# Interleaved weight-unit order for the first two output-projection pairs of the fox mixer, with earlier filler slots and a moved weight split

A Trainium2 kernel in raw Bass, reviewed for correctness before it was run.

## The reference

~~~python
import math
import jax, jax.numpy as jnp
from jax import lax
import numpy as np
D_MODEL = 1024
BATCH = 1
SEQ = 512
DEPTH = 2
CHUNK = 64
N_MIXERS = 3
N_FOX = len(range(0, DEPTH, N_MIXERS))
N_SWA = len(range(1, DEPTH, N_MIXERS))
N_RWKV = len(range(2, DEPTH, N_MIXERS))
HEAD_DIM = 64
FOX_HEADS = D_MODEL // HEAD_DIM
FOX_QBLOCK = 128
SWA_Q_HEADS = D_MODEL // HEAD_DIM
SWA_GROUP = 8
SWA_KV_HEADS = SWA_Q_HEADS // SWA_GROUP
SWA_WINDOW = 128
SWA_BAND = SWA_WINDOW // CHUNK
SWA_QKV = (SWA_Q_HEADS + 2 * SWA_KV_HEADS) * HEAD_DIM
RWKV_HEADS = D_MODEL // HEAD_DIM
RWKV_DECAY_LORA = 64
RWKV_A_LORA = 64
RWKV_GATE_LORA = 128
RWKV_GN_EPS = 64e-5
D_FF = 2816
RMS_EPS = 1e-6
kernel_name = "hybrid_fox_swa_rwkv7_macaron"
F32 = jnp.float32
def rms_norm(x, g):
    xf = x.astype(F32)
    y = xf * lax.rsqrt(jnp.mean(xf * xf, axis=-1, keepdims=True) + RMS_EPS)
    return (y * g.astype(F32)).astype(x.dtype)
def swiglu(x, w_in, w_out):
    gate, up = jnp.split(x @ w_in, 2, axis=-1)
    return (jax.nn.silu(gate) * up) @ w_out
def fox_mixer(x, w_in, b_f, w_o):
    B, T, D = x.shape
    H, Dh, QB = FOX_HEADS, HEAD_DIM, FOX_QBLOCK
    proj = x @ w_in
    q, k, v, f_logit = jnp.split(proj, [D, 2 * D, 3 * D], axis=-1)
    to_heads = lambda t: t.reshape(B, T, H, Dh).transpose(0, 2, 1, 3)
    q, k, v = to_heads(q), to_heads(k), to_heads(v)
    log_f = jax.nn.log_sigmoid((f_logit + b_f).astype(F32))
    c = jnp.cumsum(log_f, axis=1).transpose(0, 2, 1)
    nb = T // QB
    q_blocks = q.reshape(B, H, nb, QB, Dh).transpose(2, 0, 1, 3, 4)
    c_blocks = c.reshape(B, H, nb, QB).transpose(2, 0, 1, 3)
    q_pos = jnp.arange(T).reshape(nb, QB)
    k_pos = jnp.arange(T)
    scale = HEAD_DIM ** -0.5
    def block(args):
        qb, cb, pb = args
        s = jnp.einsum('bhqd,bhkd->bhqk', qb, k, preferred_element_type=F32) * scale
        s = s + cb[..., None] - c[:, :, None, :]
        s = jnp.where(pb[:, None] >= k_pos[None, :], s, -jnp.inf)
        p = jax.nn.softmax(s, axis=-1)
        return jnp.einsum('bhqk,bhkd->bhqd', p.astype(v.dtype), v)
    o = lax.map(block, (q_blocks, c_blocks, q_pos))
    o = o.transpose(1, 0, 3, 2, 4).reshape(B, T, D)
    return (o @ w_o).astype(x.dtype)
def swa_mixer(x, w_in, b_in, sinks, w_o):
    B, T, D = x.shape
    Hkv, G, Dh = SWA_KV_HEADS, SWA_GROUP, HEAD_DIM
    proj = x @ w_in + b_in
    q, k, v = jnp.split(proj, [SWA_Q_HEADS * Dh, (SWA_Q_HEADS + Hkv) * Dh], axis=-1)
    nc = T // CHUNK
    q = q.reshape(B, nc, CHUNK, Hkv, G, Dh)
    k = k.reshape(B, nc, CHUNK, Hkv, Dh)
    v = v.reshape(B, nc, CHUNK, Hkv, Dh)
    def band(t):
        padded = jnp.pad(t, ((0, 0), (SWA_BAND - 1, 0), (0, 0), (0, 0), (0, 0)))
        return jnp.concatenate([padded[:, j:j + nc] for j in range(SWA_BAND)], axis=2)
    kb, vb = band(k), band(v)
    key_chunk = (jnp.arange(nc)[:, None] + (jnp.arange(SWA_BAND * CHUNK) // CHUNK)[None, :]
                 - (SWA_BAND - 1))
    valid = (key_chunk >= 0)[None, :, None, None, None, :]
    s = jnp.einsum('bnqhgd,bnkhd->bnhgqk', q, kb, preferred_element_type=F32) * (Dh ** -0.5)
    s = jnp.where(valid, s, -jnp.inf)
    sink = sinks.astype(F32).reshape(Hkv, G)[None, None, :, :, None, None]
    m = jnp.maximum(jnp.max(s, axis=-1, keepdims=True), sink)
    p = jnp.exp(s - m)
    p = p / (jnp.sum(p, axis=-1, keepdims=True) + jnp.exp(sink - m))
    o = jnp.einsum('bnhgqk,bnkhd->bnqhgd', p.astype(vb.dtype), vb).reshape(B, T, D)
    return (o @ w_o).astype(x.dtype)
def rwkv7_mixer(x, mu, w_rkv, w0, w1, w2, a0, a1, a2, g1, g2, k_k, k_a, r_k, gn_w, gn_b, w_o):
    B, T, D = x.shape
    H, N = RWKV_HEADS, HEAD_DIM
    xx = jnp.pad(x, ((0, 0), (1, 0), (0, 0)))[:, :-1] - x
    mix = lambda i: x + xx * mu[i]
    xrkv = jnp.stack([mix(0), mix(1), mix(2)])
    r, k, v = jnp.einsum('pbtd,pde->pbte', xrkv, w_rkv)
    xw, xa, xg = mix(3), mix(4), mix(5)
    w_log = -jax.nn.softplus(-(w0 + jnp.tanh(xw @ w1) @ w2).astype(F32)) - 0.5
    decay = jnp.exp(-jnp.exp(w_log))
    a = jax.nn.sigmoid((a0 + (xa @ a1) @ a2).astype(F32))
    g = jax.nn.sigmoid(xg @ g1) @ g2
    r, k, v = r.astype(F32), k.astype(F32), v.astype(F32)
    kk = (k * k_k.astype(F32)).reshape(B, T, H, N)
    kk = kk / jnp.maximum(jnp.sqrt(jnp.sum(kk * kk, axis=-1, keepdims=True)), 1e-12)
    k = k * (1.0 + (a - 1.0) * k_a.astype(F32))
    heads = lambda t: t.reshape(B, T, H, N)
    rh, kh, vh, ah, wh = heads(r), heads(k), heads(v), heads(a), heads(decay)
    a_vec, b_vec = -kk, kk * ah
    to_time = lambda t: jnp.moveaxis(t, 1, 0)
    def step(S, inp):
        rt, wt, kt, vt, at, bt = inp
        sa = jnp.einsum('bhvk,bhk->bhv', S, at)
        S = S * wt[:, :, None, :] + sa[..., None] * bt[:, :, None, :] + vt[..., None] * kt[:, :, None, :]
        return S, jnp.einsum('bhvk,bhk->bhv', S, rt)
    S0 = jnp.zeros((B, H, N, N), F32)
    _, y = lax.scan(step, S0, tuple(to_time(t) for t in (rh, wh, kh, vh, a_vec, b_vec)))
    y = jnp.moveaxis(y, 0, 1)
    mean = jnp.mean(y, axis=-1, keepdims=True)
    var = jnp.mean(jnp.square(y - mean), axis=-1, keepdims=True)
    y = (y - mean) * lax.rsqrt(var + RWKV_GN_EPS)
    y = y * gn_w.astype(F32).reshape(H, N) + gn_b.astype(F32).reshape(H, N)
    y = y + jnp.sum(rh * kh * r_k.astype(F32), axis=-1, keepdims=True) * vh
    y = y.reshape(B, T, D).astype(x.dtype) * g
    return (y @ w_o).astype(x.dtype)
def setup_inputs(seed: int = 0) -> dict:
    key = jax.random.key(seed)
    ks = iter(jax.random.split(key, 32))
    nrm = lambda shape, s: jax.random.normal(next(ks), shape, F32) * s
    uni = lambda shape, lo, hi: jax.random.uniform(next(ks), shape, F32, lo, hi)
    D, H = D_MODEL, FOX_HEADS
    return {
        "x": nrm((BATCH, SEQ, D), 1.0),
        "norm_g": 1.0 + nrm((DEPTH, 3, D), 0.02),
        "ffn_w_in": nrm((DEPTH, 2, D, 2 * D_FF), D ** -0.5),
        "ffn_w_out": nrm((DEPTH, 2, D_FF, D), D_FF ** -0.5),
        "fox_w_in": nrm((N_FOX, D, 3 * D + H), D ** -0.5),
        "fox_b_f": uni((N_FOX, H), 1.0, 4.0),
        "fox_w_o": nrm((N_FOX, D, D), D ** -0.5),
        "swa_w_in": nrm((N_SWA, D, SWA_QKV), D ** -0.5),
        "swa_b_in": nrm((N_SWA, SWA_QKV), 0.02),
        "swa_sinks": nrm((N_SWA, SWA_Q_HEADS), 1.0),
        "swa_w_o": nrm((N_SWA, D, D), D ** -0.5),
        "rwkv_mu": uni((N_RWKV, 6, D), 0.0, 1.0),
        "rwkv_w_rkv": nrm((N_RWKV, 3, D, D), D ** -0.5),
        "rwkv_w0": uni((N_RWKV, D), -6.0, -1.0),
        "rwkv_w1": nrm((N_RWKV, D, RWKV_DECAY_LORA), 0.1 * D ** -0.5),
        "rwkv_w2": nrm((N_RWKV, RWKV_DECAY_LORA, D), 0.1 * RWKV_DECAY_LORA ** -0.5),
        "rwkv_a0": nrm((N_RWKV, D), 0.1),
        "rwkv_a1": nrm((N_RWKV, D, RWKV_A_LORA), D ** -0.5),
        "rwkv_a2": nrm((N_RWKV, RWKV_A_LORA, D), 0.5 * RWKV_A_LORA ** -0.5),
        "rwkv_g1": nrm((N_RWKV, D, RWKV_GATE_LORA), D ** -0.5),
        "rwkv_g2": nrm((N_RWKV, RWKV_GATE_LORA, D), RWKV_GATE_LORA ** -0.5),
        "rwkv_k_k": 0.85 + nrm((N_RWKV, D), 0.05),
        "rwkv_k_a": 1.0 + nrm((N_RWKV, D), 0.05),
        "rwkv_r_k": nrm((N_RWKV, RWKV_HEADS, HEAD_DIM), 0.1),
        "rwkv_gn_w": 1.0 + nrm((N_RWKV, D), 0.02),
        "rwkv_gn_b": nrm((N_RWKV, D), 0.02),
        "rwkv_w_o": nrm((N_RWKV, D, D), D ** -0.5),
        "final_g": 1.0 + nrm((D,), 0.02),
    }
def reference(x, norm_g, ffn_w_in, ffn_w_out, fox_w_in, fox_b_f, fox_w_o,
              swa_w_in, swa_b_in, swa_sinks, swa_w_o,
              rwkv_mu, rwkv_w_rkv, rwkv_w0, rwkv_w1, rwkv_w2, rwkv_a0, rwkv_a1, rwkv_a2,
              rwkv_g1, rwkv_g2, rwkv_k_k, rwkv_k_a, rwkv_r_k, rwkv_gn_w, rwkv_gn_b, rwkv_w_o,
              final_g):
    h = x
    for i in range(DEPTH):
        kind, j = i % N_MIXERS, i // N_MIXERS
        h = h + 0.5 * swiglu(rms_norm(h, norm_g[i, 0]), ffn_w_in[i, 0], ffn_w_out[i, 0])
        u = rms_norm(h, norm_g[i, 1])
        if kind == 0:
            m = fox_mixer(u, fox_w_in[j], fox_b_f[j], fox_w_o[j])
        elif kind == 1:
            m = swa_mixer(u, swa_w_in[j], swa_b_in[j], swa_sinks[j], swa_w_o[j])
        else:
            m = rwkv7_mixer(u, rwkv_mu[j], rwkv_w_rkv[j], rwkv_w0[j], rwkv_w1[j], rwkv_w2[j],
                            rwkv_a0[j], rwkv_a1[j], rwkv_a2[j], rwkv_g1[j], rwkv_g2[j],
                            rwkv_k_k[j], rwkv_k_a[j], rwkv_r_k[j], rwkv_gn_w[j], rwkv_gn_b[j],
                            rwkv_w_o[j])
        h = h + m
        h = h + 0.5 * swiglu(rms_norm(h, norm_g[i, 2]), ffn_w_in[i, 1], ffn_w_out[i, 1])
    return rms_norm(h, final_g)
_drawn_inputs = setup_inputs
def setup_inputs(seed=0):
    import zlib
    import numpy as np
    out = dict(_drawn_inputs(seed))
    spreads = {}
    factors = {'norm_g': 2.794, 'swa_b_in': 3.353, 'swa_sinks': 8.0, 'final_g': 3.119}
    for name, (base, spread) in spreads.items():
        noise = np.random.default_rng([zlib.crc32(name.encode()), seed]).standard_normal(out[name].shape)
        drawn = base * np.exp(spread * noise) if base else spread * noise
        out[name] = __import__('jax').numpy.asarray(drawn.astype(out[name].dtype))
    for name, factor in factors.items():
        out[name] = (out[name] * factor).astype(out[name].dtype)
    return out
~~~

## The kernel before

This version passed the check below.

Parts that the change does not touch are left out, as marked.

~~~python
from contextlib import ExitStack
import numpy as np
import concourse.bass as bass
from concourse import mybir
F32 = mybir.dt.float32
F32R = mybir.dt.float32r
BF16 = mybir.dt.bfloat16
ALU = mybir.AluOpType
ACT = mybir.ActivationFunctionType
AX_X = mybir.AxisListType.X
P = 128
SEQ = 512
D = 1024
DFF = 2816
HEADS = 16
DH = 64
KV_HEADS = 2
TB = SEQ // P
KB = D // P
FB = DFF // P
PAIRS = HEADS // 2
RMS_EPS = 1e-6
QSCALE = DH ** -0.5
MASKED = -1e30
RAW = 4
SPLIT = 2
UNIT = 1024
LOOK = SPLIT
IN_BODIES = FB // 2
IN_UNITS = 4
OUT_KBS = [range(3 * u, 3 * u + 3) for u in range(6)] + [range(18, 20), range(20, 22)]
OUT_COLS = 3 * 256
OUT_BODIES = 2
WO_KBS = [range(0, 4), range(4, 8)]
WARM = 7
FIRST_ORDER = (0, 2, 1, 3)
FIRST_AT = (11264, 10240)
LAST_PAIR = (KB // 2 - 1) * len(OUT_KBS)
FFN_UNITS = IN_BODIES * IN_UNITS + (KB // 2) * len(OUT_KBS)
WO_UNITS = (KB // 2) * len(WO_KBS)
V_UNITS = 8
FOX_UNITS = 1 + V_UNITS + 2 * PAIRS + WO_UNITS
SWA_UNITS = 2 + PAIRS + WO_UNITS
FFN_BASE = [0, FFN_UNITS + FOX_UNITS, 2 * FFN_UNITS + FOX_UNITS, 3 * FFN_UNITS + FOX_UNITS + SWA_UNITS]
MIX_BASE = [FFN_UNITS, 3 * FFN_UNITS + FOX_UNITS]
FOX_BASE, SWA_BASE = MIX_BASE
FOX_KEYS = [(i + 1) * P for i in range(TB)]
FOX_BANK = [2, 2, 3, 4]
FOX_BANK_AT = [0, P, 0, 0]
FOX_P_AT = [sum(FOX_KEYS[:i]) for i in range(TB)]
CHUNK = 64
CHUNKS = SEQ // CHUNK
HALF = CHUNKS // 2
GROUP_PAIRS = PAIRS // KV_HEADS
ORDER = (3, 2, 0, 1)
def build(nc, x, gains, ffn_in, ffn_out, mix_w, fox_b, swa_bq, swa_bk, swa_bv, sinks, y):
    ctx = ExitStack()
    with ctx:
        def sb(name, shape, dt=F32):
            return ctx.enter_context(nc.sbuf_tensor(name, shape, dt))
        def sem(name):
            return ctx.enter_context(nc.semaphore(name))
# ... lines 63 to 67 left out
        V_AT, O_AT, PT_AT, K_AT, Q_AT = 0, 4096, 8192, 9216, 10240
        FOX_Q_AT = [[9216, 9216], [9728, 10240]]
        FOX_K_AT = [10752, 11264]
# ... lines 71 to 109 left out
        bank = [ctx.enter_context(nc.psum_tensor(f"bank{b}", [P, 512], F32)) for b in range(8)]
# ... lines 111 to 228 left out
        VS_AT = V_AT + SEQ
# ... lines 230 to 237 left out
        def _(sp):
# ... lines 239 to 241 left out
            def load_small():
# ... lines 243 to 246 left out
                for par in range(2):
                    sp.dma_start(sink[64 * par:64 * par + 64, :], sinks[par:par + 1, :].to_broadcast([64, PAIRS]))\
                      .then_inc(small_loaded, 16)
            def load(slot, src, cols, wait=None):
                if wait is not None:
                    sp.wait_ge(w_ready, wait)
                sp.dma_start(raw[:, slot, 0:cols], src).then_inc(raw_loaded[slot], 16)
            def load_ffn(f):
                base = FFN_BASE[f]
# ... lines 256 to 258 left out
                def load_first():
                    x_tokens = x.rearrange("(t p) d -> p t d", p=P)
                    sp.dma_start(raw[:, 0, 0:512], ffn_in[0, 0, 0][:, 0:512]).then_inc(raw_begun, 16)
                    sp.dma_start(x_piece(0)[:, :, 0:P], x_tokens[:, :, 0:P]).then_inc(x_begun, 16)
                    sp.dma_start(raw[:, 0, 512:UNIT], ffn_in[0, 0, 0][:, 512:UNIT]).then_inc(raw_loaded[0], 16)
                    sp.dma_start(x_piece(0)[:, :, P:2 * P], x_tokens[:, :, P:2 * P]).then_inc(x_loaded[0], 16)
                    for n in range(1, IN_UNITS):
# ... lines 266 to 275 left out
                with sp.Fori(0, (KB // 2) * len(OUT_KBS) // RAW) as i:
                    for r in range(RAW):
                        load((out + r) % RAW, ffn_out[f, i, r], OUT_COLS, out + 4 * i + r - RAW + 1)
            def load_mixer(base, first, units):
                for n in range(units):
                    load((base + n) % RAW, mix_w[first + n], UNIT, base + n - RAW + 1)
# ... lines 282 to 364 left out
        def _(pe):
            def products(out, pairs, first, last):
                n = 3 * len(pairs)
                k = 0
# ... lines 369 to 388 left out
            def row_sums(nn):
                pe.wait_ge(diag_ready, nn + 1)
                pe.matmul(bank[5][:, :], ones[:, :], diag[:, :], start=True, stop=True).then_inc(row_sum, 1)
            def turn_x(m):
                if m == 0:
# ... lines 394 to 453 left out
            def ffn(f, nn):
                base = FFN_BASE[f]
                def in_body(i):
                    peeled = type(i) is int
                    for r in range(IN_UNITS):
                        slot = (base + r) % SPLIT
                        pe.wait_ge(w_ready, base + 4 * i + r + 1)
                        if not peeled and r == 0:
                            pe.wait_ge(gate_scaled, FB * f + 2 * i)
                        if not peeled and r == 2:
                            pe.wait_ge(up_scaled, FB * f + 2 * i)
                        for q in range(4):
                            kb = 4 * (r % 2) + q
                            if peeled and r < 2:
                                pe.wait_ge(u_ready, 8 * nn + kb + 1)
                            for c in range(2):
# ... lines 470 to 472 left out
                        mm.then_inc(unit_used, 1)
                        if peeled and r == 1:
                            token_sums(nn, 5)
                        if peeled and r == 2:
                            row_sums(nn)
                if f == 0:
                    first_body()
                else:
                    in_body(0)
                with pe.Fori(1, IN_BODIES) as i:
                    in_body(i)
                pe.wait_ge(a_ready, FB * (f + 1) - 4)
                out_stage(base + IN_BODIES * IN_UNITS, nn + 1, OUT_KBS, 0, final_wait=FB * (f + 1), last=f == 3)
            def out_pair(n, m, ready, per_pair):
                for k, kbs in enumerate(WO_KBS):
                    at = n + len(WO_KBS) * m + k
                    for q, kb in enumerate(kbs):
                        if q == 0:
                            pe.wait_ge(w_ready, at + 1)
                        if m < 2:
                            pe.wait_ge(ready, per_pair * (kb + 1))
                        for c in range(2):
                            a = q * 256 + c * P
                            o_at = O_AT + kb * SEQ
                            mm = products(bank[2 * m + c][:, :], [(w(at % SPLIT, a, a + P), wide(o_at, o_at + SEQ))],
                                          kb == 0, kb == KB - 1)
                        if q == len(kbs) - 1:
                            mm.then_inc(unit_used, 1)
                        yield
            def first_out_pairs(n, order, free, ready, per_pair, scores_read):
                pair_0, pair_1 = (out_pair(n, m, ready, per_pair) for m in range(2))
                pe.wait_ge(*free)
                for k, m in enumerate(order):
                    if m and 1 not in order[:k]:
                        pe.wait_ge(*scores_read)
                    next(pair_1 if m else pair_0)
                    yield
                next(pair_1)
                for _ in pair_0:
                    pass
                for _ in pair_1:
                    pass
            def mixer_out_stage(n, nn, fill, ready, per_pair):
                for _ in fill:
                    pass
                pe.wait_ge(h_ready, 8 * nn)
                for m in range(2, KB // 2):
                    for _ in out_pair(n, m, ready, per_pair):
                        pass
            def out_stage(base, nn, kbs, at, final_wait=None, last=False):
                units = 2 * len(kbs)
                def body(i, count=units):
                    for r in range(count):
                        mp, k = divmod(r, len(kbs))
                        slot = (base + r) % SPLIT
                        pe.wait_ge(w_ready, base + units * i + r + 1)
                        if k == 0:
                            pe.wait_ge(h_ready, 8 * nn + 4 * i + 2 * mp - 2)
                        if final_wait is not None:
                            if r == len(kbs) - 2:
                                pe.wait_ge(a_ready, final_wait)
# ... lines 534 to 627 left out
            def fox(nn):
# ... lines 629 to 660 left out
                def score(t, i):
# ... lines 662 to 668 left out
                    pe.matmul(out[:, nk - P:nk], ident_bf[:, :], causal[:, :],
                              start=False, stop=True).then_inc(scored, 1)
                def turn(t, kb):
                    at = TB * t + kb
# ... lines 673 to 680 left out
                def value(t, kb):
                    at = TB * t + kb
                    pe.wait_ge(pt_ready, at + 1)
                    if kb == 0:
                        pe.wait_ge(*((o_ready, t) if t else (v_ready, 2 * TB)))
                    v_at = V_AT + kb * D + t * DH
                    p_at = PT_AT + (at % 2) * SEQ
                    cols = SEQ - kb * P
                    products(bank[7][0:DH, kb * P:SEQ],
                             [(wide(v_at, v_at + DH), wide(p_at, p_at + cols))], kb == 0, kb == TB - 1)\
                        .then_inc(pv_done, 1)
                def fillers(n):
                    for m in range(2, 2 * PAIRS):
                        yield from project(n + m - 2, m % 2, (qk_scaled, m - 1))
                    yield from first_out_pairs(n + 2 * PAIRS - 2, [0] * 7 + [1], (qk_scaled, 2 * PAIRS), o_ready, 2,
                                               (expd, TB * HEADS))
                fill = fillers(n)
                n += 2 * PAIRS - 2 + len(WO_KBS)
                AHEAD = 3
                for _ in range(AHEAD):
                    next(fill)
                for t in range(HEADS + 1):
                    j = t // 2
                    steps = ["f", "f"]
                    if t < HEADS:
                        steps += [("s", 3), "f", ("s", 2), "f"]
                    if t:
                        steps += [("t", 0), "f"]
                    if t < HEADS:
                        steps += [("s", 0), ("s", 1)]
                    if t:
                        steps += [("t", 1), "f", ("v", 0), ("t", 2), "f", ("v", 1), ("t", 3), "f", ("v", 2)]
                    steps += ["f"] * (KB - steps.count("f"))
                    if t:
                        steps += [("v", 3)]
                    allowed = {HEADS - 3: range(KB - AHEAD), HEADS - 2: (0, 3, 6), HEADS - 1: (0, 3, 6),
                               HEADS: (0, 4)}.get(t, range(KB))
                    fillers = 0
                    for s in steps:
                        if s == "f":
                            if fillers in allowed:
                                next(fill, None)
                            fillers += 1
                        elif s[0] == "s":
                            if s[1] == 3:
                                if t == 0:
                                    pe.wait_ge(decay_placed, 1)
                                    pe.wait_ge(v_ready, TB + 1)
                                pe.wait_ge(picked, t + 1)
                                pe.wait_ge(qk_copied, 2 * j + 2)
                                pe.wait_ge(qk_ready, 2 * j + 2)
                            if t:
                                pe.wait_ge(expd, TB * t)
                            score(t, s[1])
                        elif s[0] == "t":
                            turn(t - 1, s[1])
                        else:
                            value(t - 1, s[1])
                mixer_out_stage(n - len(WO_KBS), nn + 1, fill, o_ready, 2)
            def window(nn):
                n = SWA_BASE
# ... lines 742 to 841 left out
        def _(act):
            act.dma_start(gain[:, :], gains).then_inc(gain_loaded, 16)
            def split_hi(r, base, cols, count):
                act.wait_ge(raw_loaded[(base + r) % RAW], count)
                slot = (base + r) % SPLIT
                act.activation(w_hi[:, slot, 0:cols], raw[:, (base + r) % RAW, 0:cols], ACT.Copy)\
                   .then_inc(w_hi_ready, 1)
            def split_next(used, base, r, turn_of, cols=UNIT):
                act.wait_ge(unit_used, used)
                q = r + LOOK
                split_hi(q, base, cols, 16 * (turn_of + (base + q) // RAW + 1))
            def scaled_block(nn, i4, r):
# ... lines 854 to 857 left out
                act.activation(dyn(u_hi if nn < 6 else h, m_at), dyn(h, m_at), ACT.Copy,
                               scale=gain[:, bass.ds(8 * nn + i4 + r, 1)]).then_inc(u_hi_ready, 1)
            def square(i4, r):
                act.activation(sq[:, r % 2, :], dyn(h, (i4 + r) * SEQ), ACT.Square).then_inc(sq_ready, 1)
            def post_pair(nn, i4, r):
                for c in range(2):
                    act.wait_ge(acc_ready, 9 * (nn - 1) + i4 + r + c)
# ... lines 865 to 869 left out
                if nn == 6:
                    for c in range(2):
                        scaled_block(nn, i4, r + c)
            def first_hi(n, a, b, loaded, done):
                act.wait_ge(loaded, 16)
                act.activation(first_unit(w_hi, wide_hi, n, a, b), raw[:, n, a:b], ACT.Copy).then_inc(done, 1)
            def first_u_hi(m):
                act.wait_ge(x_turned, m + 1)
# ... lines 878 to 899 left out
            def ffn(f, nn, last):
                base = FFN_BASE[f]
                def in_body(i):
                    for r in range(IN_UNITS):
# ... lines 904 to 907 left out
                        else:
                            split_next(base + 4 * i + r + 1, base, r, i)
                        if type(i) is int and r == 2:
                            row_copy(nn)
                        if r == 2:
# ... lines 913 to 915 left out
                                               g_scaled_buf[:, c * SEQ:(c + 1) * SEQ], ACT.Silu)\
                                   .then_inc(silu_ready, 1)
                        if r == 3:
                            for c in range(2):
                                act.wait_ge(prod_ready, FB * f + 2 * i + c + 1)
                                act.activation(dyn(wide_hi, 2 * SEQ * i + c * SEQ),
                                               up_buf[:, c * SEQ:(c + 1) * SEQ], ACT.Copy)\
                                   .then_inc(a_hi_ready, 1)
                in_body(0)
                with act.Fori(1, IN_BODIES) as i:
                    in_body(i)
                out_stage(base + IN_BODIES * IN_UNITS, nn + 1, OUT_KBS, OUT_COLS, last)
            def out_stage(base, nn, kbs, cols, last=False, first_split=False):
                units = 2 * len(kbs)
                def body(i, count=units):
                    for r in range(count):
                        if first_split and i == 0 and r == 0:
                            continue
                        if last and i == OUT_BODIES - 1 and r + LOOK >= count:
                            last_hi(base, r + LOOK - count)
                            if r == count - 1:
                                for k in range(2, 5):
                                    last_hi(base, k)
                        else:
                            split_next(base + units * i + r + 1, base, r, units // RAW * i,
                                       cols if r + LOOK < units else UNIT)
                        if r % len(kbs) == len(kbs) - 1:
                            post_pair(nn, 4 * i, 2 * (r // len(kbs)))
                if last:
                    body(0)
                    body(1, len(kbs))
                    for k in range(5, len(kbs)):
                        last_hi(base, k)
                    return
                if first_split:
                    for i in range(OUT_BODIES):
                        body(i)
                else:
                    with act.Fori(0, OUT_BODIES) as i:
                        body(i)
            def last_hi(base, k):
                n = base + LAST_PAIR + k
                used = {5: base + LAST_PAIR - 1, 6: base + LAST_PAIR, 7: base + LAST_PAIR}.get(k, base)
                cols = len(OUT_KBS[k]) * 256
                act.wait_ge(unit_used, used)
                act.wait_ge(raw_loaded[n % RAW], 16 * (n // RAW + 1))
                act.activation(last_pair_part(w_hi, u_hi, k, 0, cols), raw[:, n % RAW, 0:cols], ACT.Copy)\
                   .then_inc(w_hi_ready, 1)
            def last_square(n, c, side):
# ... lines 965 to 977 left out
            def project_hi(count, j, is_q):
                act.wait_ge(qk_scaled, count)
                for par in range(2):
                    own = slice(64 * par, 64 * par + 64)
# ... lines 982 to 991 left out
            def fox(nn):
# ... lines 993 to 998 left out
                for k in range(1, V_UNITS):
# ... lines 1000 to 1013 left out
                    if k % 4 == 3:
                        for t in range(TB):
                            act.wait_ge(rstd_ready, nn + 1)
                            a = V_AT + t * D + (k // 4) * 512
                            act.activation(wide_hi[:, a:a + 512], bank[4 * (k // 4) + t][:, :], ACT.Copy,
                                           scale=rstd[:, t:t + 1]).then_inc(v_hi_ready, 1)
                    if k == 3:
                        act.wait_ge(decay_ready, 1)
# ... lines 1022 to 1031 left out
                for t in range(HEADS + 1):
# ... lines 1033 to 1043 left out
                    def exp(i):
                        nk = FOX_KEYS[i]
                        act.wait_ge(nmax_ready, TB * t + (TB if i < 2 else ORDER.index(i) + 1))
                        act.activation(prob[b][:, FOX_P_AT[i]:FOX_P_AT[i] + nk],
                                       bank[FOX_BANK[i]][:, FOX_BANK_AT[i]:FOX_BANK_AT[i] + nk], ACT.Exp,
                                       bias=nmax[:, b, i:i + 1], accum_out=psum_p[:, b, i:i + 1])\
                           .then_inc(expd, 1)
                    if t:
                        pt_hi(0)
# ... lines 1053 to 1064 left out
                        act.wait_ge(scored, TB * (t + 1))
                        project_hi(t + 3, j + 1, b == 0)
                    if t:
                        pt_hi(2)
                        pt_hi(3)
                    if j + 1 < PAIRS:
                        project_copy(j + 1, b == 0)
                    if t:
                        par, jo = (t - 1) % 2, (t - 1) // 2
                        act.wait_ge(pv_done, TB * t)
                        act.activation(wide_hi[64 * par:64 * par + 64, O_AT + jo * SEQ:O_AT + (jo + 1) * SEQ],
                                       bank[7][0:DH, :], ACT.Copy).then_inc(o_hi_ready, 1)
                    if j + 1 < PAIRS or t == HEADS - 1:
                        step(n)
                        n += 1
                out_stage(n - 1, nn + 1, WO_KBS, UNIT, first_split=True)
            def window_q_hi(j):
                act.wait_ge(w_q_scaled, j + 1)
                for par in range(2):
                    own = slice(64 * par, 64 * par + 64)
                    last = act.activation(window_q(wide_hi, 0, par, j), chunks(scaled[own, :]), ACT.Identity,
                                          bias=bq_scaled[own, j:j + 1])
                last.then_inc(w_q_hi_ready, 1)
            def first_q_copy():
                for par in range(2):
                    own = slice(64 * par, 64 * par + 64)
                    last = act.activation(window_q(wide_hi, 1, par, 0), chunks(scaled[own, :]), ACT.Identity,
                                          bias=bq_scaled[own, 0:1])
# ... lines 1093 to 1186 left out
        def _(dve):
            def split_lo(n_mod, count, cols=UNIT):
                dve.wait_ge(w_hi_ready, count)
                s, r = n_mod % SPLIT, n_mod % RAW
                dve.tensor_tensor(w_lo[:, s, 0:cols], raw[:, r, 0:cols], f32(w_hi[:, s, 0:cols]),
                                  ALU.subtract).then_inc(w_ready, 1)
            def residual(i4, r, src, scale):
                m_at = (i4 + r) * SEQ
                dve.scalar_tensor_tensor(out=dyn(h, m_at), in0=src, scalar=scale, in1=dyn(h, m_at),
# ... lines 1196 to 1217 left out
            def diagonals(nn):
# ... lines 1219 to 1222 left out
                last.then_inc(diag_ready, 1)
            def first_lo(n, a, b, hi_done, count, done):
                dve.wait_ge(hi_done, count)
                dve.tensor_tensor(first_unit(w_lo, wide_lo, n, a, b), raw[:, n, a:b],
                                  f32(first_unit(w_hi, wide_hi, n, a, b)), ALU.subtract).then_inc(done, 1)
            def first_u_lo(m):
                if m == 0:
# ... lines 1230 to 1253 left out
            def ffn(f, nn, last):
                base = FFN_BASE[f]
                def in_body(i):
                    first = type(i) is int
                    for r in range(IN_UNITS):
# ... lines 1259 to 1271 left out
                        if r == (2 if first else 1):
                            dve.wait_ge(unit_used, base + 4 * i + (3 if f == 0 and first else 2))
                            if first:
                                dve.wait_ge(row_ready, nn + 1)
# ... lines 1276 to 1287 left out
                                dve.tensor_tensor(up, up, silu_buf[:, c * SEQ:(c + 1) * SEQ], ALU.mult)\
                                   .then_inc(prod_ready, 1)
                            for c in range(2):
                                dve.wait_ge(a_hi_ready, FB * f + 2 * i + c + 1)
                                dve.tensor_tensor(dyn(wide_lo, 2 * SEQ * i + c * SEQ),
                                                  up_buf[:, c * SEQ:(c + 1) * SEQ],
                                                  f32(dyn(wide_hi, 2 * SEQ * i + c * SEQ)), ALU.subtract)\
                                   .then_inc(a_ready, 1)
                in_body(0)
                with dve.Fori(1, IN_BODIES) as i:
                    in_body(i)
                out_stage(base + IN_BODIES * IN_UNITS, nn + 1, OUT_KBS, 0.5, OUT_COLS, last)
            def out_stage(base, nn, kbs, scale, cols, last=False, first_split=False):
                units = 2 * len(kbs)
                def body(i, count=units):
                    for r in range(count):
                        if first_split and i == 0 and r == 0:
                            continue
                        if last and i == OUT_BODIES - 1 and r + LOOK >= count:
                            last_lo(base, r + LOOK - count)
                            if r == count - 1:
                                for k in range(2, 5):
                                    last_lo(base, k)
                        else:
                            split_lo(base + r + LOOK, base + units * i + r + LOOK + 1,
                                     cols if r + LOOK < units else UNIT)
                        if r % len(kbs) == len(kbs) - 1:
                            mp = r // len(kbs)
                            dve.wait_ge(unit_used, base + units * i + r + 1)
                            first_bank = 4 * i + 2 * mp if first_split else 4 + 2 * mp
                            for c in range(2):
                                residual(4 * i, 2 * mp + c, bank[first_bank + c][:, :], scale)
                            for c in range(2):
                                if nn < 6:
                                    scaled_lo(nn, 4 * i, 2 * mp + c)
                                add_squares(nn, 4 * i, 2 * mp + c)
                if last:
                    body(0)
                    body(1, len(kbs))
                    for k in range(5, len(kbs)):
                        last_lo(base, k)
                elif first_split:
                    for i in range(OUT_BODIES):
                        body(i)
# ... lines 1332 to 1334 left out
            def last_lo(base, k):
                n = base + LAST_PAIR + k
                cols = len(OUT_KBS[k]) * 256
                dve.wait_ge(w_hi_ready, n + 1)
                dve.tensor_tensor(last_pair_part(w_lo, u_lo, k, 0, cols), raw[:, n % RAW, 0:cols],
                                  f32(last_pair_part(w_hi, u_hi, k, 0, cols)), ALU.subtract).then_inc(w_ready, 1)
            def last_residual(c, side):
                tokens = slice(256 * side, 256 * side + 256)
# ... lines 1343 to 1346 left out
            def last_gain(n, c, side):
                tokens = slice(256 * side, 256 * side + 256)
                dve.wait_ge(h_ready, 8 * 6 + n)
                dve.tensor_scalar(y_scaled_in[:, c, tokens], blk(h, 6 + c)[:, tokens], gain[:, 8 * 6 + 6 + c:8 * 6 + 7 + c],
                                  None, ALU.mult).then_inc(last_scaled, 1)
            def last_mean_squares(side):
                dve.wait_ge(tok_sum, 6 + side)
# ... lines 1354 to 1364 left out
            def fox(nn):
# ... lines 1366 to 1376 left out
                dve.wait_ge(f_chain, 1)
                dve.tensor_scalar(x0, x0, bf[:, 0:1], None, ALU.add).then_inc(f_chain, 1)
                dve.wait_ge(f_chain, 2)
                dve.scalar_tensor_tensor(out=x1, in0=x0, scalar=-1.0, in1=x0, op0=ALU.mult, op1=ALU.max)\
                   .then_inc(f_chain, 1)
                dve.tensor_scalar(x3, x0, 0.0, None, ALU.min).then_inc(f_chain, 1)
                def project_scaled(n, is_q, count):
                    if count:
# ... lines 1385 to 1387 left out
                    if is_q:
                        dve.scalar_tensor_tensor(out=scaled, in0=bank[0][:, :], scalar=QSCALE, in1=rstd_row[:, :],
                                                 op0=ALU.mult, op1=ALU.mult).then_inc(qk_scaled, 1)
                    else:
                        dve.tensor_tensor(scaled, bank[1][:, :], rstd_row[:, :], ALU.mult).then_inc(qk_scaled, 1)
                def project_lo(count, j, is_q):
                    dve.wait_ge(qk_hi_ready, count)
# ... lines 1395 to 1428 left out
                for t in range(HEADS + 1):
                    j = t // 2
                    b = t % 2
                    def pt_lo(kb):
# ... lines 1433 to 1436 left out
                        dve.tensor_tensor(wide_lo[:, a:a + cols], bank[5 + at % 2][:, 0:cols],
                                          f32(wide_hi[:, a:a + cols]), ALU.subtract).then_inc(pt_ready, 1)
                    def row_max(i):
                        dve.wait_ge(scored, TB * t + (TB if i < 2 else ORDER.index(i) + 1))
                        dve.tensor_reduce(nmax[:, b, i:i + 1],
                                          bank[FOX_BANK[i]][:, FOX_BANK_AT[i]:FOX_BANK_AT[i] + FOX_KEYS[i]],
                                          AX_X, ALU.max, negate=True).then_inc(nmax_ready, 1)
                    if t < HEADS:
                        if t >= 2:
                            dve.wait_ge(expd, TB * (t - 1))
                        row_max(3)
                        row_max(2)
# ... lines 1449 to 1461 left out
                    if t < HEADS:
                        dve.wait_ge(expd, TB * (t + 1))
                        dve.reciprocal(rsum[:, b, :], psum_p[:, b, :]).then_inc(rsum_ready, 1)
                        dve.wait_ge(rsum_ready, t + 1)
                        for i in ORDER:
                            part = prob[b][:, FOX_P_AT[i]:FOX_P_AT[i] + FOX_KEYS[i]]
                            last = dve.tensor_scalar(part, part, rsum[:, b, i:i + 1], None, ALU.mult)
                        last.then_inc(p_ready, 1)
                    if t:
                        par, jo = (t - 1) % 2, (t - 1) // 2
                        rows = slice(64 * par, 64 * par + 64)
                        a = O_AT + jo * SEQ
                        dve.wait_ge(o_hi_ready, t)
                        dve.tensor_tensor(wide_lo[rows, a:a + SEQ], bank[7][0:DH, :], f32(wide_hi[rows, a:a + SEQ]),
                                          ALU.subtract).then_inc(o_ready, 1)
                    if j + 1 < PAIRS or t == HEADS - 1:
                        step(n)
                        n += 1
                out_stage(n - 1, nn + 1, WO_KBS, 1.0, UNIT, first_split=True)
            def window_q_lo(j):
                dve.wait_ge(w_q_hi_ready, j + 1)
                for par in range(2):
                    own = slice(64 * par, 64 * par + 64)
                    last = dve.scalar_tensor_tensor(out=window_q(wide_lo, 0, par, j), in0=chunks(scaled[own, :]),
                                                    scalar=bq_scaled[own, j:j + 1],
                                                    in1=f32(window_q(wide_hi, 0, par, j)),
                                                    op0=ALU.add, op1=ALU.subtract)
                last.then_inc(w_q_ready, 1)
            def window_k_lo(g):
                dve.wait_ge(w_k_hi_ready, g + 1)
                own, a = slice(64 * g, 64 * g + 64), K_AT + g * SEQ
# ... lines 1493 to 1504 left out
            def window(nn):
# ... lines 1506 to 1526 left out
                dve.wait_ge(w_v_scaled, 1)
                dve.tensor_scalar(sq[:, 0, :], sq[:, 0, :], bv[:, 0:1], None, ALU.add).then_inc(w_v_biased, 1)
                step(n)
                n += 1
                for j in range(PAIRS + 1):
                    b = j % 2
                    def row_max(half):
# ... lines 1534 to 1537 left out
                        dve.tensor_reduce(part, bank[2 + half][:, :].rearrange("p (n k) -> p n k", k=P),
                                          AX_X, ALU.max, negate=True).then_inc(w_maxed, 1)
                        dve.wait_ge(w_maxed, 2 * j + half + 1)
                        dve.tensor_scalar(part, part, nsink[:, j:j + 1], None, ALU.min).then_inc(w_nmax_ready, 1)
                    def pt_lo(half):
                        a = PT_AT + half * SEQ
# ... lines 1544 to 1614 left out
def lay_out(inputs):
    a = {k: np.asarray(v) for k, v in inputs.items()}
    kb, pad = KB, np.zeros
    def columns(w, n):
        return w.reshape(kb, P, n, P).transpose(2, 1, 0, 3).reshape(n, P, UNIT)
    def wo(w):
        return w.reshape(2, 4, P, KB // 2, 256).transpose(3, 0, 2, 1, 4).reshape(WO_UNITS, P, UNIT)
    w_in = a["ffn_w_in"].reshape(4, 2, 4, P, 2, IN_BODIES, 256)
    ffn_in = w_in.transpose(0, 5, 4, 1, 3, 2, 6).reshape(4, IN_BODIES, IN_UNITS, P, UNIT)
    w_out = a["ffn_w_out"].reshape(4, FB, P, KB // 2, 256).transpose(0, 3, 2, 1, 4)
    ffn_out = pad((4, KB // 2, len(OUT_KBS), P, 3, 256), w_out.dtype)
    for u, kbs in enumerate(OUT_KBS):
        ffn_out[:, :, u, :, 0:len(kbs)] = w_out[:, :, :, kbs[0]:kbs[-1] + 1]
    ffn_out = ffn_out.reshape(4, KB // 2 * len(OUT_KBS) // RAW, RAW, P, OUT_COLS)
    fox = a["fox_w_in"][0]
    w_f = pad((1, P, UNIT), fox.dtype)
    w_f[0, :, 0:kb * HEADS] = fox[:, 3 * D:].reshape(kb, P, HEADS).transpose(1, 0, 2).reshape(P, kb * HEADS)
    w_v = fox[:, 2 * D:3 * D].reshape(4, 2, P, 2, 512).transpose(3, 0, 2, 1, 4).reshape(V_UNITS, P, UNIT)
    qk = np.stack([columns(fox[:, 0:D], PAIRS), columns(fox[:, D:2 * D], PAIRS)], 1).reshape(2 * PAIRS, P, UNIT)
    swa = a["swa_w_in"][0]
    kv = columns(swa[:, D:D + 2 * P], 2)
    mix_w = np.concatenate([w_v[0:1], w_f, w_v[1:5], qk[0:2], w_v[5:], qk[2:], wo(a["fox_w_o"][0]),
                            kv, columns(swa[:, 0:D], PAIRS), wo(a["swa_w_o"][0])])
    b = a["swa_b_in"][0]
    return {
        "x": a["x"].reshape(SEQ, D),
        "gains": np.concatenate([a["norm_g"].reshape(6, D), a["final_g"].reshape(1, D)]).reshape(7 * KB, P).T,
        "ffn_in": ffn_in,
        "ffn_out": ffn_out,
        "mix_w": mix_w,
        "fox_b": a["fox_b_f"].reshape(HEADS, 1),
        "swa_bq": b[0:D].reshape(PAIRS, P).transpose(1, 0),
        "swa_bk": b[D:D + P].reshape(P, 1),
        "swa_bv": b[D + P:D + 2 * P].reshape(P, 1),
        "sinks": a["swa_sinks"].reshape(PAIRS, 2).transpose(1, 0),
    }
def kernel(**inputs):
    import concourse.bacc as bacc
    from concourse.bass_utils import run_bass_kernel_spmd
    nc = bacc.Bacc("TRN2", target_bir_lowering=False, num_devices=1)
    arrays = {k: np.ascontiguousarray(v) for k, v in lay_out(inputs).items()}
    args = {k: nc.dram_tensor(k + "_dram", v.shape, mybir.dt.from_np(v.dtype), kind="ExternalInput").ap()
            for k, v in arrays.items()}
    y = nc.dram_tensor("y_dram", (SEQ, D), F32, kind="ExternalOutput").ap()
# ... lines 1659 to 1662 left out
~~~

## The change

The change overlaps more of the fox output projection with the last attention heads. The units of the first two column pairs are stored and consumed in the order (0,0), (1,0), (0,1), (1,1). Pair 0 can then run seven of its eight row blocks during heads 13 to 15, and pair 1 can run inside the tail iteration while the last head's values are still being formed. The weight split that used to happen at t = 15 moves to t = 14, and the ACT and DVE output stages learn through `ends=(2, 3)` when each pair is complete.

~~~diff
--- before.py
+++ after.py
@@ -31,8 +31,9 @@
 OUT_KBS = [range(3 * u, 3 * u + 3) for u in range(6)] + [range(18, 20), range(20, 22)]
 OUT_COLS = 3 * 256
 OUT_BODIES = 2
 WO_KBS = [range(0, 4), range(4, 8)]
+WO_ORDER = ((0, 0), (1, 0), (0, 1), (1, 1), (2, 0), (2, 1), (3, 0), (3, 1))
 WARM = 7
 FIRST_ORDER = (0, 2, 1, 3)
 FIRST_AT = (11264, 10240)
 LAST_PAIR = (KB // 2 - 1) * len(OUT_KBS)
@@ -482,11 +483,11 @@
                 with pe.Fori(1, IN_BODIES) as i:
                     in_body(i)
                 pe.wait_ge(a_ready, FB * (f + 1) - 4)
                 out_stage(base + IN_BODIES * IN_UNITS, nn + 1, OUT_KBS, 0, final_wait=FB * (f + 1), last=f == 3)
-            def out_pair(n, m, ready, per_pair):
+            def out_pair(n, m, ready, per_pair, unit_of=lambda m, k: len(WO_KBS) * m + k):
                 for k, kbs in enumerate(WO_KBS):
-                    at = n + len(WO_KBS) * m + k
+                    at = n + unit_of(m, k)
                     for q, kb in enumerate(kbs):
                         if q == 0:
                             pe.wait_ge(w_ready, at + 1)
                         if m < 2:
@@ -498,8 +499,23 @@
                                           kb == 0, kb == KB - 1)
                         if q == len(kbs) - 1:
                             mm.then_inc(unit_used, 1)
                         yield
+            def interleaved(m, k):
+                return WO_ORDER.index((m, k))
+            def fox_out_pairs(n):
+                pairs = [out_pair(n, m, o_ready, 2, interleaved) for m in range(2)]
+                pe.wait_ge(qk_scaled, 2 * PAIRS)
+                for _ in range(PAIRS - 1):
+                    next(pairs[0])
+                    yield
+                pe.wait_ge(expd, TB * HEADS)
+                for _ in range(PAIRS - 1):
+                    next(pairs[1])
+                    yield
+                for pair in pairs:
+                    for _ in pair:
+                        pass
             def first_out_pairs(n, order, free, ready, per_pair, scores_read):
                 pair_0, pair_1 = (out_pair(n, m, ready, per_pair) for m in range(2))
                 pe.wait_ge(*free)
                 for k, m in enumerate(order):
@@ -691,10 +707,9 @@
                         .then_inc(pv_done, 1)
                 def fillers(n):
                     for m in range(2, 2 * PAIRS):
                         yield from project(n + m - 2, m % 2, (qk_scaled, m - 1))
-                    yield from first_out_pairs(n + 2 * PAIRS - 2, [0] * 7 + [1], (qk_scaled, 2 * PAIRS), o_ready, 2,
-                                               (expd, TB * HEADS))
+                    yield from fox_out_pairs(n + 2 * PAIRS - 2)
                 fill = fillers(n)
                 n += 2 * PAIRS - 2 + len(WO_KBS)
                 AHEAD = 3
                 for _ in range(AHEAD):
@@ -712,10 +727,10 @@
                         steps += [("t", 1), "f", ("v", 0), ("t", 2), "f", ("v", 1), ("t", 3), "f", ("v", 2)]
                     steps += ["f"] * (KB - steps.count("f"))
                     if t:
                         steps += [("v", 3)]
-                    allowed = {HEADS - 3: range(KB - AHEAD), HEADS - 2: (0, 3, 6), HEADS - 1: (0, 3, 6),
-                               HEADS: (0, 4)}.get(t, range(KB))
+                    allowed = {HEADS - 3: range(KB - AHEAD + 1), HEADS - 2: (0, 3, 6), HEADS - 1: (0, 3, 6),
+                               HEADS: (3, 4, 5, 6, 7)}.get(t, range(KB))
                     fillers = 0
                     for s in steps:
                         if s == "f":
                             if fillers in allowed:
@@ -924,10 +939,11 @@
                 in_body(0)
                 with act.Fori(1, IN_BODIES) as i:
                     in_body(i)
                 out_stage(base + IN_BODIES * IN_UNITS, nn + 1, OUT_KBS, OUT_COLS, last)
-            def out_stage(base, nn, kbs, cols, last=False, first_split=False):
+            def out_stage(base, nn, kbs, cols, last=False, first_split=False, ends=None):
                 units = 2 * len(kbs)
+                pair_ends = (len(kbs) - 1, units - 1)
                 def body(i, count=units):
                     for r in range(count):
                         if first_split and i == 0 and r == 0:
                             continue
@@ -938,10 +954,11 @@
                                     last_hi(base, k)
                         else:
                             split_next(base + units * i + r + 1, base, r, units // RAW * i,
                                        cols if r + LOOK < units else UNIT)
-                        if r % len(kbs) == len(kbs) - 1:
-                            post_pair(nn, 4 * i, 2 * (r // len(kbs)))
+                        done = ends if ends is not None and type(i) is int and i == 0 else pair_ends
+                        if r in done:
+                            post_pair(nn, 4 * i, 2 * done.index(r))
                 if last:
                     body(0)
                     body(1, len(kbs))
                     for k in range(5, len(kbs)):
@@ -1073,12 +1090,12 @@
                         par, jo = (t - 1) % 2, (t - 1) // 2
                         act.wait_ge(pv_done, TB * t)
                         act.activation(wide_hi[64 * par:64 * par + 64, O_AT + jo * SEQ:O_AT + (jo + 1) * SEQ],
                                        bank[7][0:DH, :], ACT.Copy).then_inc(o_hi_ready, 1)
-                    if j + 1 < PAIRS or t == HEADS - 1:
+                    if j + 1 < PAIRS or t == HEADS - 2:
                         step(n)
                         n += 1
-                out_stage(n - 1, nn + 1, WO_KBS, UNIT, first_split=True)
+                out_stage(n - 1, nn + 1, WO_KBS, UNIT, first_split=True, ends=(2, 3))
             def window_q_hi(j):
                 act.wait_ge(w_q_scaled, j + 1)
                 for par in range(2):
                     own = slice(64 * par, 64 * par + 64)
@@ -1296,10 +1313,11 @@
                 in_body(0)
                 with dve.Fori(1, IN_BODIES) as i:
                     in_body(i)
                 out_stage(base + IN_BODIES * IN_UNITS, nn + 1, OUT_KBS, 0.5, OUT_COLS, last)
-            def out_stage(base, nn, kbs, scale, cols, last=False, first_split=False):
+            def out_stage(base, nn, kbs, scale, cols, last=False, first_split=False, ends=None):
                 units = 2 * len(kbs)
+                pair_ends = (len(kbs) - 1, units - 1)
                 def body(i, count=units):
                     for r in range(count):
                         if first_split and i == 0 and r == 0:
                             continue
@@ -1310,10 +1328,11 @@
                                     last_lo(base, k)
                         else:
                             split_lo(base + r + LOOK, base + units * i + r + LOOK + 1,
                                      cols if r + LOOK < units else UNIT)
-                        if r % len(kbs) == len(kbs) - 1:
-                            mp = r // len(kbs)
+                        done = ends if ends is not None and type(i) is int and i == 0 else pair_ends
+                        if r in done:
+                            mp = done.index(r)
                             dve.wait_ge(unit_used, base + units * i + r + 1)
                             first_bank = 4 * i + 2 * mp if first_split else 4 + 2 * mp
                             for c in range(2):
                                 residual(4 * i, 2 * mp + c, bank[first_bank + c][:, :], scale)
@@ -1473,12 +1492,12 @@
                         a = O_AT + jo * SEQ
                         dve.wait_ge(o_hi_ready, t)
                         dve.tensor_tensor(wide_lo[rows, a:a + SEQ], bank[7][0:DH, :], f32(wide_hi[rows, a:a + SEQ]),
                                           ALU.subtract).then_inc(o_ready, 1)
-                    if j + 1 < PAIRS or t == HEADS - 1:
+                    if j + 1 < PAIRS or t == HEADS - 2:
                         step(n)
                         n += 1
-                out_stage(n - 1, nn + 1, WO_KBS, 1.0, UNIT, first_split=True)
+                out_stage(n - 1, nn + 1, WO_KBS, 1.0, UNIT, first_split=True, ends=(2, 3))
             def window_q_lo(j):
                 dve.wait_ge(w_q_hi_ready, j + 1)
                 for par in range(2):
                     own = slice(64 * par, 64 * par + 64)
@@ -1632,9 +1651,10 @@
     w_v = fox[:, 2 * D:3 * D].reshape(4, 2, P, 2, 512).transpose(3, 0, 2, 1, 4).reshape(V_UNITS, P, UNIT)
     qk = np.stack([columns(fox[:, 0:D], PAIRS), columns(fox[:, D:2 * D], PAIRS)], 1).reshape(2 * PAIRS, P, UNIT)
     swa = a["swa_w_in"][0]
     kv = columns(swa[:, D:D + 2 * P], 2)
-    mix_w = np.concatenate([w_v[0:1], w_f, w_v[1:5], qk[0:2], w_v[5:], qk[2:], wo(a["fox_w_o"][0]),
+    mix_w = np.concatenate([w_v[0:1], w_f, w_v[1:5], qk[0:2], w_v[5:], qk[2:],
+                            wo(a["fox_w_o"][0])[[2 * m + k for m, k in WO_ORDER]],
                             kv, columns(swa[:, 0:D], PAIRS), wo(a["swa_w_o"][0])])
     b = a["swa_b_in"][0]
     return {
         "x": a["x"].reshape(SEQ, D),
~~~

## The check

The check is the build for the chip, then a run in the instruction-level simulator with its race detector on. The run must end, and the outputs must be finite and agree with the reference within bounds. The ways it can end:

A. it passes
B. a data race: two accesses to the same memory (SBUF, PSUM or DRAM) that nothing orders, a PSUM bank conflict among them
C. a semaphore race: a wait that different increments can meet, or an increment or clear that is not ordered with a wait and can change what the wait sees
D. deadlock or hang: instructions wait on each other for ever, whether the build finds the cycle, the simulator stops, or the run times out
E. NaN or inf turns up in an output or on the way
F. wrong values: finite, but they differ from the reference by more than the check allows
G. a read of memory that was never written or still holds another tile's data, or an access out of bounds
H. the build refuses the kernel: no space, an operand or instruction that the hardware rules do not allow, or a check of the builder such as low-precision accumulation
I. the chip stops the program with an error

## The review, before the run

**Layout and unit numbers.** `lay_out` permutes the fox wo units by `[2 * m + k for m, k in WO_ORDER]`. The PE indexes them with `WO_ORDER.index((m, k))`, so the two agree. Pairs 2 and 3 keep positions 4 to 7, which is what the default `unit_of` gives in `mixer_out_stage`. The swa weights keep their old order. Call the first wo unit W.

**Order of `unit_used`.** The PE finishes W at pair 0 kb 3, W+1 at pair 1 kb 3, W+2 at pair 0 kb 7 and W+3 at pair 1 kb 7. This matches the index order that the split waits assume. `ends=(2, 3)` then makes the residual read banks 0/1 after W+2 and banks 2/3 after W+3, which is right.

**PSUM.** Pair 0 uses banks 0 and 1 after `qk_scaled` 16. Pair 1 uses banks 2 and 3 after `expd` 64. The open groups sit in different banks, so no `first_mm` clears another group's bits (the Trainium skill, PSUM page).

**Filler count.** Each project unit has eight steps: 1024 columns are 8 × 128, and the old budget 3 + 13·8 + 5 = 112 = 14·8 fits exactly.
- t = 13 now takes six fillers, so one reaches pair 0 kb 0.
- t = 14 takes kb 1 to 3.
- t = 15 takes kb 4 to 6.
- t = 16 takes five, `HEADS: (3, 4, 5, 6, 7)`, which are pair 1 kb 0, 1, 2, 3 and 4.

**t = 13, f5.** It waits for `qk_scaled` 16 before v0 and t2 of head 12. DVE runs `project_scaled(n, b == 0, t + 2)` before `pt_lo(1)` and `pt_lo(2)`, and the PE raises the `unit_used` it waits for at f4, so the DVE scaling cannot depend on t2. This closes.

**t = 14 step.** ACT and DVE wait for W to be used, which happens at PE t = 14 f6. They then split W+2 into W's slot. The PE needs W+2 at t = 15 f0, after that iteration. `o_ready` 10, 12 and 14 for kb 4 to 6 are reached by the end of DVE t = 14. This closes.

**t = 16, the place that deserves least trust.** For t = 16 the step list is f f t0 f t1 f v0 t2 f v1 t3 f v2 f f v3. Fillers 6 and 7 both stand before `("v", 3)`.
- Filler 6 is pair 1 kb 3. It finishes W+1 and raises `unit_used` to W+2.
- Filler 7 is pair 1 kb 4, the first block of unit (1,1). That is W+3, so the PE executes `pe.wait_ge(w_ready, at + 1)` with value W+4.

W+3 shares a slot with W+1, so it cannot be split before filler 6. The in-loop step at t = 14 split only W+2, and no later step exists in the loop. W+3 is split at r = 1 of `out_stage(..., first_split=True, ends=(2, 3))`, which ACT and DVE enter only after their t = 16 iteration.

In that iteration ACT executes `act.wait_ge(pv_done, TB * t)` with value 64. The 64th increment is `value(15, 3)`, which the PE issues after filler 7. DVE is held too, by `dve.wait_ge(o_hi_ready, t)` with 16.

The cycle is: PE filler 7 waits for `w_ready` W+4; that needs the DVE and ACT output stage; that needs `pv_done` 64; that needs v3, which is behind filler 7 on the PE. `w_ready` stops at W+3 and `pv_done` at 63.

The old schedule spent only two fillers at t = 16. They reached pair 1 kb 0, whose unit the t = 15 step had already split. It entered no further unit until after v3. Four fillers at t = 16 would avoid the cycle.

**Other checks.** Raw slots are reloaded on `w_ready` as before. The new wo code adds no uninitialised read and no dtype change. Accumulation still runs kb 0 to 7 per bank, so the values would be right if the run ended.

Chances: A 5%, B 2%, C 1%, D 89%, E 0%, F 1%, G 1%, H 1%, I 0%.

Forecast: D

## The result

The version deadlocked.

~~~text
DeadlockException: Deadlock detected!
simulate(): machine quiescent with 13 timeline(s) still parked — deadlock:
  core 0 I-213: parked on SemWait { wait: SyncWait { sync_type: semaphore, id: 120, ant_name: Some("w_ready"), wait_mode: sem_ge_imm, wait_value: Some(105), wait_reg: None }, receive_overhead_ns: 0 }
  core 0 I-2907: parked on SemWait { wait: SyncWait { sync_type: semaphore, id: 120, ant_name: Some("w_ready"), wait_mode: sem_ge_imm, wait_value: Some(105), wait_reg: None }, receive_overhead_ns: 12 }
  core 0 I-664: parked on SemWait { wait: SyncWait { sync_type: semaphore, id: 132, ant_name: Some("ms_ready"), wait_mode: sem_ge_imm, wait_value: Some(3), wait_reg: None }, receive_overhead_ns: 35 }
  core 0 I-666: parked on DeviceAcquire { device: Engine { engine: Pool, component: WAIT_STAGE }, role: OTHER, parts: DeviceParts { mask: 65535, mode: 0 } }
  core 0 I-7055: parked on SemWait { wait: SyncWait { sync_type: semaphore, id: 166, ant_name: Some("pv_done"), wait_mode: sem_ge_imm, wait_value: Some(64), wait_reg: None }, receive_overhead_ns: 8 }
  core 0 I-7057: parked on DeviceAcquire { device: Engine { engine: Activation, component: WAIT_STAGE }, role: OTHER, parts: DeviceParts { mask: 65535, mode: 0 } }
  core 0 I-9181: parked on SemWait { wait: SyncWait { sync_type: semaphore, id: 167, ant_name: Some("o_hi_ready"), wait_mode: sem_ge_imm, wait_value: Some(16), wait_reg: None }, receive_overhead_ns: 7 }
  core 0 I-9183: parked on DeviceAcquire { device: Engine { engine: DVE, component: WAIT_STAGE }, role: OTHER, parts: DeviceParts { mask: 65535, mode: 0 } }
  core 0 I-9185: parked on DeviceAcquire { device: Engine { engine: DVE, component: WAIT_STAGE }, role: OTHER, parts: DeviceParts { mask: 65535, mode: 0 } }
  core 0 I-9187: parked on DeviceAcquire { device: Engine { engine: DVE, component: WAIT_STAGE }, role: OTHER, parts: DeviceParts { mask: 65535, mode: 0 } }
  core 0 I-9188: parked on DeviceAcquire { device: Engine { engine: DVE, component: WAIT_STAGE }, role: OTHER, parts: DeviceParts { mask: 65535, mode: 0 } }
  core 0 I-9190: parked on DeviceAcquire { device: Engine { engine: DVE, component: WAIT_STAGE }, role: OTHER, parts: DeviceParts { mask: 65535, mode: 0 } }
  core 0 I-9192: parked on DeviceAcquire { device: Engine { engine: DVE, component: WAIT_STAGE }, role: OTHER, parts: DeviceParts { mask: 65535, mode: 0 } }
  Core 0: DVE waits for ACT, ACT waits for PE, PE waits for DVE.
  The program has branches, so an instruction said to be still to come may never run.
[cut]
~~~

## The repair

A later version passed the same check. Against the failing version:

~~~diff
--- before.py
+++ after.py
@@ -723,19 +723,19 @@
                         steps += [("t", 0), "f"]
                     if t < HEADS:
                         steps += [("s", 0), ("s", 1)]
                     if t:
                         steps += [("t", 1), "f", ("v", 0), ("t", 2), "f", ("v", 1), ("t", 3), "f", ("v", 2)]
                     steps += ["f"] * (KB - steps.count("f"))
                     if t:
                         steps += [("v", 3)]
                     allowed = {HEADS - 3: range(KB - AHEAD + 1), HEADS - 2: (0, 3, 6), HEADS - 1: (0, 3, 6),
-                               HEADS: (3, 4, 5, 6, 7)}.get(t, range(KB))
+                               HEADS: (3, 4, 5, 6)}.get(t, range(KB))
                     fillers = 0
                     for s in steps:
                         if s == "f":
                             if fillers in allowed:
                                 next(fill, None)
                             fillers += 1
                         elif s[0] == "s":
                             if s[1] == 3:
                                 if t == 0:
~~~

## Why

The fault is `HEADS: (3, 4, 5, 6, 7)` in `allowed`, which lets one filler too many run before the last value product.

**Numbers.** `FFN_UNITS` is 11 × 4 + 4 × 8 = 76, so the fox mixer starts at unit 76. Its wo units begin at 76 + 1 + 8 + 16 = 101. With `WO_ORDER`, unit 101 is (0, 0), 102 is (1, 0), 103 is (0, 1) and 104 is (1, 1). `out_pair` runs `pe.wait_ge(w_ready, at + 1)` on the first block of each unit. Unit 104 therefore needs `w_ready` 105, the value in the tool's message.

**Order on the PE.** By the review's filler budget, pair 0 has run kb 0 to 6 before t = 16. That budget takes eight steps for each `project`, whose body is left out. At t = 16 the step list is f0 f1 t0 f2 t1 f3 v0 t2 f4 v1 t3 f5 v2 f6 f7 v3. Fillers f3 to f7 are pair 1 kb 0, 1, 2, 3 and 4. f6 finishes unit 102, and f7 opens unit 104 with the wait for 105. `("v", 3)`, the 64th `pv_done` increment, stands after f7 in the PE's program.

**Order on ACT and DVE.** The step at t = 14 is the last one inside the head loop. `out_stage` is called with `first_split=True`, so it skips r = 0, the split of unit 103, and its r = 1 splits unit 104. ACT reaches that call only after `act.wait_ge(pv_done, TB * t)`, which is 64 at t = 16. DVE reaches it only after `dve.wait_ge(o_hi_ready, t)`, which is 16, and ACT's copy behind the `pv_done` wait provides that increment.

**The cycle.** The PE holds v3 behind its wait for `w_ready` 105. DVE holds that increment behind its wait for `o_hi_ready` 16. ACT holds that one behind its wait for `pv_done` 64, which is v3. The tool reports the same ring: "DVE waits for ACT, ACT waits for PE, PE waits for DVE." All three values match.

**Bystanders.** Two instructions are parked on `w_ready` 105. By the formula `base + n - RAW + 1`, the load of unit 108 also waits for 105, because it reuses the raw slot of unit 104. That fits an SP instruction as the second waiter. The `DeviceAcquire` entries on ACT and DVE are consistent with instructions queued behind the parked waits. The `ms_ready` waiter is outside the ring the tool names, and its producer is among the lines left out.

**The repair.** It changes one line, to `HEADS: (3, 4, 5, 6)`. The PE now stops after pair 1 kb 3, which has finished unit 102, and issues v3. ACT and DVE leave their loops and split unit 104. The PE meets the same wait while `mixer_out_stage` drains `fill`, where nothing that ACT or DVE needs for that split stands behind it. This is a cure: the wait stays and the ring is broken by order.

The lines that interleave the units, move the step to `HEADS - 2`, add `ends=(2, 3)` and widen t = 13 by one filler are unchanged in the passing version. They are not faulty by themselves, though the interleaving and the filler counts before t = 16 fix which unit f7 opens.

The tool message does not name the engine of I-213 or of I-2907; the order of the ids, set beside the order of the engine blocks in the code, suggests that I-2907 is the PE's. It also does not show whether a split of unit 104 inside the t = 16 iteration, ahead of the `pv_done` wait, would allow five fillers; that is not run.

## On a chip

It would hang on a chip as well, because the three engines wait on semaphores whose increments stand behind one another's waits. This rests on the code's order and on the Trainium skill, "Debugging Trainium Hangs", which lists an unsatisfiable set of semaphore waits as a cause of kernel hangs; nothing was run on a chip.

## The review in hindsight

The forecast was D and the cause is the one found. The deciding step was writing out the t = 16 list and seeing that "Fillers 6 and 7 both stand before `("v", 3)`", then asking which weight unit filler 7 opens and who splits it. The predicted values, `w_ready` W+4 with `pv_done` 64 and `o_hi_ready` 16, are the tool's 105, 64 and 16, since W is 101.

The statement "Four fillers at t = 16 would avoid the cycle" is the repair that passed. The review left W as a symbol and did not mention the SP load that waits for the same `w_ready` value; neither changed the conclusion. The checks it closed on layout, banks and `unit_used` order also hold in the passing version, which keeps those lines.

## What to carry to other kernels

When filler work is moved ahead of an engine's critical instruction, list every wait in that filler and find where the matching increment stands in the other engines' programs. If the increment comes after a wait on the critical instruction itself, the schedule is a ring. Do the count at each unit boundary: here four fillers passed and the fifth, which opened the next weight unit, deadlocked.
